# A change to a kernel

A Trainium2 kernel in raw Bass. Each change is traced through the code before it is run; then its result is given, and at the end why.

## The inputs

From the reference program:

~~~python
D_MODEL = 1024
BATCH = 1
SEQ = 256
DEPTH = 2
N_A_LAYERS = DEPTH // 2
N_B_LAYERS = DEPTH - N_A_LAYERS
QB = 128
DA_HEAD_DIM = 64
DA_HEADS = D_MODEL // (2 * DA_HEAD_DIM)
DA_QK = DA_HEADS * 2 * DA_HEAD_DIM
DA_V = DA_HEADS * 2 * DA_HEAD_DIM
DA_IN = 2 * DA_QK + DA_V + DA_V
LAMBDA_INIT = tuple(0.8 - 0.6 * math.exp(-0.3 * l) for l in range(N_A_LAYERS))
SB_HEAD_DIM = 64
SB_HEADS = D_MODEL // SB_HEAD_DIM
SB_W = SB_HEADS * SB_HEAD_DIM
SB_IN = SB_W + SB_W
ROPE_THETA = 500000.0
ROT_DIM = DA_HEAD_DIM // 4
RMS_EPS = 1e-6
N_AB_LAYERS = (DEPTH + 1) // 2
N_C_LAYERS = DEPTH // 2
M_HEADS = 4
M_QK_DIM = 64
M_V_DIM = 128
M_CHUNK = 64
GATE_SOFTCAP = 15.0
G_HEADS = 4
G_K_DIM = 128
G_V_DIM = 128
G_CHUNK = 64
SHORT_CONV = 4
C_HEADS = 8
C_K_DIM = D_MODEL // C_HEADS
C_V_DIM = D_MODEL // C_HEADS
C_CHUNK = 32
D_FF = 2816
FFN_CONV = 3
EPS = 1e-6
M_QK = M_HEADS * M_QK_DIM
M_V = M_HEADS * M_V_DIM
G_QK = G_HEADS * G_K_DIM
G_V = G_HEADS * G_V_DIM
def setup_inputs(seed=0):
    out = dict(first_inputs(seed))
    for name, value in second_inputs(seed + 1).items():
        if name != "x":
            out[name + "_2"] = value
    return out
def setup_inputs(seed=0):
    import zlib
    import numpy as np
    out = dict(_drawn_inputs(seed))
    spreads = {}
    factors = {'a_q_norm': 3.567,
     'a_k_norm': 3.083,
     'a_lk2': 8.0,
     'a_subln': 2.781,
     'kv_norm': 4.094,
     'b_norm': 3.904,
     'norm_gains_2': 3.275,
     'ab_m_norm_2': 8.0,
     'ab_g_a_log_2': 8.0,
     'ab_g_dt_bias_2': 3.098,
     'ab_g_norm_2': 8.0,
     'c_lb_logits_2': 8.0,
     'c_norm_2': 8.0,
     'ffn_conv_b_2': 8.0}
    for name, (base, spread) in spreads.items():
        noise = np.random.default_rng([zlib.crc32(name.encode()), seed]).standard_normal(out[name].shape)
        drawn = base * np.exp(spread * noise) if base else spread * noise
        out[name] = __import__('jax').numpy.asarray(drawn.astype(out[name].dtype))
    for name, factor in factors.items():
        out[name] = (out[name] * factor).astype(out[name].dtype)
    return out
~~~

## The kernel

This version passes the check below. Parts that the changes do not touch are left out, as marked.

~~~python
import itertools
import math
import numpy as np
import concourse.bass as bass
from concourse import mybir
F32 = mybir.dt.float32
F32R = mybir.dt.float32r
I32 = mybir.dt.int32
ALU = mybir.AluOpType
ACT = mybir.ActivationFunctionType
AX = mybir.AxisListType
P = 128
D = 1024
S = 256
ST = S // P
KT = D // P
NC = 512
# ... lines 18 to 27 left out
PK = 2
PIECE = PK * NC
RAW, SPLIT, AHEAD = 6, 3, 2
# ... lines 31 to 33 left out
def _rows():
    at = 0
    for name, n in [("a_norm", 8), ("kv_norm", 8), ("b_norm", 8), ("subln", 1), ("n00", 8), ("n02", 8),
                    ("n10", 8), ("n12", 8), ("m_norm", 4), ("g_norm", 4), ("c_norm", 8), ("lb", 16),
                    ("conv_m", 16)]:
        ROW[name] = at
        at += n
    assert at <= P
# ... lines 42 to 46 left out
CONST = {}
def _const():
    at = 0
    for name, n in [("ident", P), ("causal_neg", P), ("cos", ST * ROT // 2), ("sin", ST * ROT // 2), ("upper", P),
                    ("after", P), ("sb_neg", P), ("neg_ones", P), ("ones", P), ("sb_mask", 3 * P), ("sb_bias", 3 * P),
                    ("levels", P * len(LEVELS)), ("select", 4 * P)]:
        CONST[name] = (at, n)
        at += n
    return at
N_CONST = _const()
FIRST_CONST = CONST["upper"][0]
def constant_table():
    t = np.zeros((P, N_CONST), np.float32)
    r, c = np.arange(P)[:, None], np.arange(P)[None, :]
    def put(name, value):
        at, n = CONST[name]
        t[:, at:at + n] = value
    put("ident", r == c)
    put("upper", r <= c)
    put("after", r > c)
    put("sb_neg", -(r >= c).astype(np.float32))
    put("neg_ones", -1.0)
    put("ones", 1.0)
    put("causal_neg", np.where(c <= r, 0.0, NEG))
    strict = (r < c).astype(np.float32)
    full = np.ones((P, P), np.float32)
    put("sb_mask", np.concatenate([strict, full, strict], 1))
    put("sb_bias", np.where(np.concatenate([strict, full, strict], 1) > 0, 0.0, NEG))
    put("levels", np.concatenate([(r // (2 * n) == c // (2 * n)) & (r // n % 2 == 0) & (c // n % 2 == 1)
                                  for n in LEVELS], 1))
    half = ROT // 2
    inv = np.power(np.float32(ROPE_THETA), -np.arange(half, dtype=np.float32) / np.float32(half))
    ang = np.arange(S, dtype=np.float32)[:, None] * inv.astype(np.float32)[None, :]
    for name, f in (("cos", np.cos), ("sin", np.sin)):
        put(name, f(ang).astype(np.float32).reshape(ST, P, half).transpose(1, 0, 2).reshape(P, -1))
    sel = np.zeros((P, 4, P), np.float32)
    for h in range(4):
        sel[h, h] = 1.0
    put("select", sel.reshape(P, -1))
    return t
PAR = {}
def _par():
    at = 0
    for name, n in [("qk_gain", 2 * DA_DIM), ("lam_in", 4 * DA_DIM), ("gate_bias", 16), ("a_log", 4), ("qk_col", 2)]:
        PAR[name] = (at, n)
        at += n
    return at
N_PAR = _par()
FFN_LAG = 1
def small_parameters(a):
    cols, par = np.zeros((P, 6 * P), np.float32), np.zeros((P, N_PAR), np.float32)
    def put(name, value):
        v = value.reshape(-1, P)
        cols[:, ROW[name]:ROW[name] + v.shape[0]] = v.T
    put("a_norm", a["a_norm"][0])
    put("kv_norm", a["kv_norm"])
    put("b_norm", a["b_norm"][0])
    put("subln", a["a_subln"][0])
    for l in range(2):
        put(f"n{l}0", a["norm_gains_2"][l, 0])
        put(f"n{l}2", a["norm_gains_2"][l, 2])
    put("m_norm", a["ab_m_norm_2"][0])
    put("g_norm", a["ab_g_norm_2"][0])
    put("c_norm", a["c_norm_2"][0])
    put("lb", a["c_lb_logits_2"])
    put("conv_m", a["ab_conv_m_2"][0])
    put("conv_g", a["ab_conv_g_2"][0])
    for l in range(2):
        for tap in range(3):
            put(f"tap{tap}_{l}", a["ffn_conv_w_2"][l, tap])
        put(f"bias_{l}", a["ffn_conv_b_2"][l])
    def across(name, at, value):
        i = PAR[name][0] + at
        par[:, i:i + value.shape[0]] = value
    for i, name in enumerate(("a_q_norm", "a_k_norm")):
        across("qk_gain", i * DA_DIM, a[name][0])
        par[:, PAR["qk_col"][0] + i] = np.tile(a[name][0], 2)
    for i, name in enumerate(("a_lq1", "a_lk1", "a_lq2", "a_lk2")):
        across("lam_in", i * DA_DIM, a[name][0])
    across("gate_bias", 0, a["ab_m_gate_bias_2"][0].reshape(-1))
    across("gate_bias", 8, a["ab_g_dt_bias_2"][0])
    across("a_log", 0, a["ab_g_a_log_2"][0])
    wab = a["ab_w_in_2"][0]
    gates = np.concatenate([wab[:, AB_MG:AB_MG + 8], wab[:, AB_GAB:AB_GAB + 8]], 1)
    return cols, par, np.ascontiguousarray(gates.reshape(KT, P, 16).transpose(1, 0, 2).reshape(P, -1))
A_OUT = [(0, 0), (0, 1), (1, 0), (1, 1), (0, 2), (0, 3), (1, 2), (1, 3)]
def weight_pieces(a):
    pieces = []
    def quarter(w, col, i):
        pieces.append(w[i * PK * P:(i + 1) * PK * P, col:col + NC].reshape(PK, P, NC).transpose(1, 0, 2))
    def chunks(w, first, n):
        for c in range(n):
            for i in range(4):
                quarter(w, first + c * NC, i)
    def out(w):
        for c, i in A_OUT:
            quarter(w, c * NC, i)
    def up(l, j):
        w = a["ffn_w_up_2"][l].reshape(KT, P, 2, D_FF)[:, :, :, j * P:(j + 1) * P]
        for k in (0, KT // 2):
            pieces.append(w[k:k + KT // 2].transpose(1, 2, 0, 3))
    def ffn(l):
        for j in range(FT + FFN_LAG):
            if j < FT:
                up(l, j)
            if j >= FFN_LAG:
                pieces.append(a["ffn_w_down_2"][l, (j - FFN_LAG) * P:(j - FFN_LAG + 1) * P])
    wa, wb, wab, wc = a["a_w_in"][0], a["b_w_in"][0], a["ab_w_in_2"][0], a["c_w_in_2"][0]
    for c in (0, 2, 1, 3, 4, 5, 6, 7):
        chunks(wa, c * NC, 1)
    out(a["a_w_out"][0])
    chunks(a["w_kv"], 0, 2)
    chunks(wb, 0, 2)
    chunks(a["w_kv"], D, 2)
    chunks(wb, D, 2)
    out(a["b_w_out"][0])
    for c in (1, 0, 2):
        chunks(wab, AB_GQKV + c * NC, 1)
    chunks(wab, AB_MQK, 3)
    chunks(wab, AB_GG, 1)
    out(a["ab_w_out_2"][0])
    ffn(0)
    chunks(wc, D, 2)
    chunks(wc, 0, 2)
    chunks(wc, 2 * D, 4)
    chunks(a["c_w_out_2"][0], 0, 2)
    ffn(1)
    return np.stack([p.reshape(P, PIECE) for p in pieces])
class Silent:
    def __getattr__(self, name):
        return self
    def __call__(self, *args, **kwargs):
        return self
class Engine:
    def __init__(self, nc, queue, name):
        self.queue, self.done, self.value = queue, nc.alloc_semaphore(f"{name}_done"), {}
        self.begin(Silent())
    def begin(self, q):
        self.q, self.count, self.met, self.turn = q, 0, {}, 0
    def mark(self, *step):
        self.count += 1
        if step:
            self.value[step] = self.count
        return 1
    def also(self, *step):
        self.value[step] = self.count
    def wait_ge(self, other, *step):
        value = other.value.get(step, 1)
        if self.met.get(other.done.name, 0) < value:
            self.met[other.done.name] = value
            self.q.wait_ge(other.done, value)
def build(nc, a, out):
    pe = Engine(nc, nc.tensor, "pe")
    act = Engine(nc, nc.scalar, "act")
    dve = Engine(nc, nc.vector, "dve")
    pool = Engine(nc, nc.gpsimd, "pool")
    sp = Engine(nc, nc.sync, "sp")
    def sb(name, *shape, dt=F32):
        return nc.alloc_sbuf_tensor(name, [P, *shape], dt)
    raw = [sb(f"raw{i}", PIECE) for i in range(RAW)]
    w_hi = [sb(f"w_hi{i}", PIECE, dt=F32R) for i in range(SPLIT)]
    w_lo = [sb(f"w_lo{i}", PIECE, dt=F32R) for i in range(SPLIT)]
    x_res = sb("x_res", ST, D)
    normed = sb("normed", ST, D)
    big_at = nc.sbuf_base
    big = sb("big", 4 * ST * D)
    feat = sb("feat", 16, S)
    scr_at = nc.sbuf_base
    scr = sb("scr", SCR)
    def over_scr(name, at, *shape):
        return nc.alloc_sbuf_tensor_at(name, [P, *shape], F32R, offset=scr_at + 4 * at)
    def over_big(name, at, *shape):
        return nc.alloc_sbuf_tensor_at(name, [P, *shape], F32R, offset=big_at + 4 * at)
    u_t = (sb("u_hi", KT, S, dt=F32R), over_scr("u_lo", SCR - 2048, KT, S))
    u2_t = (sb("u2_hi", KT, S, dt=F32R), over_scr("u2_lo", SCR - 4096, KT, S))
    y_t = (u2_t[0], u_t[1])
    hid = [(over_scr(f"hid_hi{i}", 2048 + i * 2 * S, S), over_scr(f"hid_lo{i}", 2048 + (2 * i + 1) * S, S))
           for i in range(2)]
    const = sb("const", N_CONST)
    cols = sb("cols", 6 * P)
    post_gain = feat[:, 0:4, :].rearrange("p a b -> p (a b)")
    par = sb("par", N_PAR)
    small = sb("small", 1024)
    gate_w = sb("gate_w", KT, 16)
    psum = nc.alloc_psum_tensor("psum", [P, 8, NC], F32)
    def c_(name, lo=0, hi=None):
        at, n = CONST[name]
        return const[:, at + lo:at + (n if hi is None else hi)]
    def col(name, j=0):
        k = ROW[name]
        return cols[:, k + j:k + j + 1]
    def view(buf, at, *dims):
        n = 1
        for d in dims:
            n *= d
        v = buf[:, at:at + n]
        if len(dims) == 1:
            return v
        names = "abcd"[:len(dims)]
        return v.rearrange(f"p ({' '.join(names)}) -> p {' '.join(names)}",
                           **{m: d for m, d in zip(names[1:], dims[1:])})
    small_at = [0]
    def tiny(*dims):
        n = int(np.prod(dims))
        v = view(small, small_at[0], *dims)
        small_at[0] += n
        assert small_at[0] <= 1024
        return v
    def by_head(v):
        return v.rearrange("p t (h n) -> p t h n", n=P)
    def bank_heads(b, n=1):
        return psum[:, b:b + n, :].rearrange("p b (j n) -> p (b j) n", n=P)
    def blk(j):
        return slice((j % 2) * P, (j % 2 + 1) * P)
    ident = c_("ident")
    in_const, in_rows, in_gain, in_first = (nc.alloc_semaphore(n) for n in ("in_const", "in_rows", "in_gain",
                                                                           "in_first"))
    in_x = [nc.alloc_semaphore(f"in_x{t}") for t in range(ST)]
    in_gate_w, in_post_gain, out_written = (nc.alloc_semaphore(n) for n in ("in_gate_w", "in_post_gain",
                                                                           "out_written"))
    arrived = [nc.alloc_semaphore(f"arrived{i}") for i in range(RAW)]
    n_pieces = a["pieces"].shape[0]
    def act_hi():
        i = act.turn
        act.turn += 1
        if i >= n_pieces:
            return
        act.q.wait_ge(arrived[i % RAW], 16 * (i // RAW + 1))
        if i >= SPLIT:
            act.wait_ge(pe, "used", i - SPLIT)
        act.q.activation(w_hi[i % SPLIT][:, :], raw[i % RAW][:, :], ACT.Copy).then_inc(act.done, act.mark("hi", i))
    def dve_lo():
        i = dve.turn
        dve.turn += 1
        if i >= n_pieces:
            return
        dve.wait_ge(act, "hi", i)
        dve.q.tensor_tensor(w_lo[i % SPLIT][:, :], raw[i % RAW][:, :], w_hi[i % SPLIT][:, :].bitcast(F32),
                            ALU.subtract).then_inc(dve.done, dve.mark("lo", i))
    def pe_take():
        i = pe.turn
        pe.turn += 1
        pe.wait_ge(dve, "lo", i)
        return i, i % SPLIT
    def mm(o, lhs, rhs, start=True, stop=True, loose=False):
        kw = {"skip_group_check": True} if loose else {}
        return pe.q.matmul(o, lhs, rhs, start=start, stop=stop, **kw)
    def mm3(o, lhs, rhs, start, stop):
        (lh, ll), (rh, rl) = lhs, rhs
        mm(o, lh, rh, start, False, True)
        mm(o, lh, rl, False, False, True)
        return mm(o, ll, rh, False, stop, True)
    def tr(o, src, n=P):
        return pe.q.transpose(o, src, ident[0:n, 0:n])
    def pe_quarter(name, c, i, kind, src_t, u, pair, free=()):
        banks = [2 * pair, 2 * pair + 1]
        n, s = pe_take()
        hi, lo = (view(w[s], 0, PK, NC) for w in (w_hi, w_lo))
        pe.wait_ge(dve, u, "lo", i)
        if i == 0:
            for step in free:
                pe.wait_ge(*step)
        for b in range(2):
            for kk in range(PK):
                k = i * PK + kk
                if kind == "tokens":
                    last = mm3(psum[:, banks[b], :], [v[:, k, b * P:(b + 1) * P] for v in src_t],
                               (hi[:, kk, :], lo[:, kk, :]), k == 0, k == KT - 1)
                else:
                    for f in (2 * b, 2 * b + 1):
                        fs = slice(f * P, (f + 1) * P)
                        last = mm3(psum[:, banks[b], (f % 2) * S:(f % 2 + 1) * S], (hi[:, kk, fs], lo[:, kk, fs]),
                                   [v[:, k, :] for v in src_t], k == 0 and f % 2 == 0, k == KT - 1)
            if b == 1:
                last.then_inc(pe.done, pe.mark("used", n))
            elif i == KT // PK - 1:
                last.then_inc(pe.done, pe.mark("half0", name, c))
        if i == KT // PK - 1:
            pe.also("half1", name, c)
    def pe_chunk(name, c, kind, src_t, u, pair, free=()):
        for i in range(4):
            pe_quarter(name, c, i, kind, src_t, u, pair, free)
    def act_token_half(name, c, dst, pair, norm=None):
        act.wait_ge(pe, "half0", name, c)
        scale = 1.0
        if norm:
            act.wait_ge(act, "rstd", norm, 0)
            scale = norm_rstd[norm][0]
        act.q.activation(dst[:, 0], psum[:, 2 * pair, :], ACT.Copy, scale=scale).then_inc(
            act.done, act.mark("ev", name, c))
    def dve_token_half(name, c, dst, pair, norm=None):
        dve.wait_ge(pe, "half1", name, c)
        if norm:
            dve.wait_ge(act, "rstd", norm, 1)
            dve.q.tensor_scalar(dst[:, 1], psum[:, 2 * pair + 1, :], norm_rstd[norm][1], None, ALU.mult).then_inc(
                dve.done, dve.mark("ev", name, c))
        else:
            dve.q.tensor_copy(dst[:, 1], psum[:, 2 * pair + 1, :]).then_inc(dve.done, dve.mark("ev", name, c))
    def act_feature_half(name, c, dst, pair, scale=1.0):
        act.wait_ge(pe, "half0", name, c)
        act.q.activation(dst[:, 0:2, :], psum[:, 2 * pair, :].rearrange("p (f t) -> p f t", f=2), ACT.Copy,
                         scale=scale).then_inc(act.done, act.mark("ev", name, c))
    def dve_feature_half(name, c, dst, pair, scale=1.0):
        dve.wait_ge(pe, "half1", name, c)
        dve.q.tensor_scalar(dst[:, 2:4, :], psum[:, 2 * pair + 1, :].rearrange("p (f t) -> p f t", f=2), scale, None,
                            ALU.mult).then_inc(dve.done, dve.mark("ev", name, c))
    def evicted(name, c):
        return [(act, "ev", name, c), (dve, "ev", name, c)]
    eps1, eps4, eps64 = tiny(1), tiny(1), tiny(1)
    def act_rstd(sums, n, dst, *step, eps=eps1):
        act.wait_ge(pool, "eps")
        act.q.activation(dst, sums, ACT.Ln, scale=1.0 / n, bias=eps).then_inc(act.done, act.mark("ln", *step))
        act.wait_ge(act, "ln", *step)
        act.q.activation(dst, dst, ACT.Exp, scale=-0.5).then_inc(act.done, act.mark("rstd", *step))
    norm_sums = {n: [tiny(1) for _ in range(ST)] for n in ("na", "nb", "n00", "n02", "n10", "n12")}
    norm_rstd = {n: [tiny(1) for _ in range(ST)] for n in norm_sums}
    def act_norm(name, dsts, x_ready):
        sums, rstd = norm_sums[name], norm_rstd[name]
        act.q.preload_act_table_set("natural_log_exp_and_others")
        for t in range(ST):
            if x_ready is None:
                act.q.wait_ge(in_x[t], 16)
            else:
                act.wait_ge(dve, *x_ready, t)
            act.q.activation(normed[:, t, :], x_res[:, t, :], ACT.Square, accum_out=sums[t]).then_inc(
                act.done, act.mark("square", name, t))
            act.wait_ge(act, "square", name, t)
            act_rstd(sums[t], D, rstd[t], name, t)
        act.wait_ge(act, "rstd", name, 1)
        for c in range(2):
            cs = slice(c * NC, (c + 1) * NC)
            act.q.activation(normed[:, 1, cs], x_res[:, 1, cs], ACT.Copy, scale=rstd[1]).then_inc(
                act.done, act.mark("normed1", name, c))
        act_features(name, dsts)
    def dve_norm(name, dsts):
        rstd = norm_rstd[name]
        dve.wait_ge(act, "rstd", name, 0)
        for c in range(2):
            cs = slice(c * NC, (c + 1) * NC)
# ... lines 386 to 391 left out
        sums, rstd = norm_sums[name], norm_rstd[name]
# ... lines 393 to 400 left out
    rms_buf = sb("rms_buf", 2 * S)
    rms_diag, rms_row = view(rms_buf, 0, ST, P), view(rms_buf, S, S)
    def dve_rms_diag(name):
        for t in range(ST):
            dve.wait_ge(act, "rstd", name, t)
            last = dve.q.tensor_scalar(rms_diag[:, t, :], ident, norm_rstd[name][t], None, ALU.mult)
# ... lines 407 to 417 left out
    def dve_feature_rms(name, c, dst, pair, scale, norm):
        dve.wait_ge(dve, "rms_row", norm)
        for b in range(2):
            dve.wait_ge(pe, f"half{b}", name, c)
            last = dve.q.scalar_tensor_tensor(dst[:, 2 * b:2 * b + 2, :],
                                              psum[:, 2 * pair + b, :].rearrange("p (f t) -> p f t", f=2), scale,
                                              rms_row.unsqueeze(1).broadcast_to([P, 2, S]), ALU.mult, ALU.mult)
        last.then_inc(dve.done, dve.mark("ev", name, c))
    def pe_feature(name, src, kk, ready, bank=None):
# ... lines 427 to 429 left out
        for j in range(2):
            for t in range(ST):
                last = tr(psum[:, b, (j * ST + t) * P:(j * ST + t + 1) * P],
                          src[:, t, (2 * kk + j) * P:(2 * kk + j + 1) * P])
        last.then_inc(pe.done, pe.mark("turned", name, kk))
    def act_feature(name, kk, dsts, turned=None, bank=None):
        b = 4 + kk if bank is None else bank
        act.wait_ge(pe, "turned", turned or name, kk)
        for (hi, lo), gain in dsts:
            for j in range(2):
                last = act.q.activation(hi[:, 2 * kk + j, :], psum[:, b, j * S:(j + 1) * S], ACT.Copy,
                                        scale=gain(2 * kk + j) if gain else 1.0)
        last.then_inc(act.done, act.mark("hi", name, kk))
    def dve_feature(name, kk, dsts, bank=None):
        b = 4 + kk if bank is None else bank
        dve.wait_ge(act, "hi", name, kk)
        for (hi, lo), gain in dsts:
            for j in range(2):
                k, x = 2 * kk + j, psum[:, b, j * S:(j + 1) * S]
                if gain:
                    last = dve.q.scalar_tensor_tensor(lo[:, k, :], x, gain(k), hi[:, k, :].bitcast(F32), ALU.mult,
                                                      ALU.subtract)
                else:
                    last = dve.q.tensor_tensor(lo[:, k, :], x, hi[:, k, :].bitcast(F32), ALU.subtract)
        last.then_inc(dve.done, dve.mark(name, "lo", kk))
    def pe_features(name, src, ready, free):
        for kk in range(KT // 2):
            pe_feature(name, src, kk, ready(kk) + free(kk))
# ... lines 458 to 463 left out
    def features_read(name):
        return lambda kk: [(dve, name, "lo", kk)]
# ... lines 466 to 476 left out
        sums, rstd = head_sums[name], head_rstd[name]
# ... lines 478 to 483 left out
            dve.q.tensor_reduce(sums[:, t, :], sq[:, t], AX.X, ALU.add).then_inc(dve.done, dve.mark("sums", name, t))
        dve.wait_ge(act, "rstd", name)
        for t in range(ST):
            dve.wait_ge(dve, "gated", name, t)
            dve.q.tensor_tensor(dst[:, t], dst[:, t], rstd[:, t, :].unsqueeze(2).broadcast_to([P, heads, P]),
                                ALU.mult).then_inc(dve.done, dve.mark("heads", name, t))
    def dve_add(name, c):
        for t in range(ST):
            dst = x_res[:, t, c * NC:(c + 1) * NC]
            dve.wait_ge(pe, f"half{t}", name, c)
            dve.q.tensor_tensor(dst, psum[:, 2 * c + t, :], dst, ALU.add).then_inc(
                dve.done, dve.mark(name, "x", t) if c else dve.mark(name, "x0", t))
    post_sums = {n: tiny(ST) for n in ("ab", "f0", "c", "f1")}
    post_rstd = {n: tiny(ST) for n in post_sums}
    def pool_post_gain(layer, which, *ready):
        for step in ready:
            pool.wait_ge(*step)
        gain = a["norm_gains_2"][layer, which, :].rearrange("(a n) -> a n", a=1).broadcast_to([P, D])
        pool.q.dma_start(post_gain, gain).then_inc(in_post_gain, 16)
    def act_add_normed(name, src, ready):
        act.q.preload_act_table_set("natural_log_exp_and_others")
        for step in ready:
            act.wait_ge(*step)
        for t in range(ST):
            if t == 1:
                act.wait_ge(dve, "times_gain", name, 1)
            act.q.activation(normed[:, t, :], src[:, t, :], ACT.Square, accum_out=post_sums[name][:, t:t + 1]).then_inc(
                act.done, act.mark("square", name, t))
        act.wait_ge(act, "square", name, 1)
        act_rstd(post_sums[name], D, post_rstd[name], name)
    def dve_add_normed(name, src, ready, gains, times_gain):
        for step in ready:
            dve.wait_ge(*step)
        dve.q.wait_ge(in_post_gain, 16 * gains)
        for t in (1, 0):
            if t == 0:
                dve.wait_ge(act, "square", name, 0)
            dve.q.tensor_tensor(times_gain[:, t, :], src[:, t, :], post_gain, ALU.mult).then_inc(
                dve.done, dve.mark("times_gain", name, t))
        dve.wait_ge(act, "rstd", name)
        for t in range(ST):
            dve.wait_ge(dve, "times_gain", name, t)
            dve.q.scalar_tensor_tensor(x_res[:, t, :], times_gain[:, t, :], post_rstd[name][:, t:t + 1], x_res[:, t, :],
                                       ALU.mult, ALU.add).then_inc(dve.done, dve.mark(name, "x", t))
    qk_gain, lam_in = (view(par, PAR[name][0], n, DA_DIM) for name, n in (("qk_gain", 2), ("lam_in", 4)))
    gate_bias, a_log, qk_col = (view(par, *PAR[name]) for name in ("gate_bias", "a_log", "qk_col"))
    def gain_of(name):
        return lambda k: col(name, k)
    def pe_start():
        pe.q.wait_ge(in_first, 32)
        for t in range(ST):
            pe.q.wait_ge(in_x[t], 16)
        for kk in range(4):
            pe_feature("na", x_res, kk, [])
    NA = [(u_t, gain_of("a_norm"))]
    def act_start():
        act.q.dma_start(x_res[:, 0, :], a["x"][0, 0:P, :]).then_inc(in_x[0], 16)
        act.q.dma_start(const[:, 0:FIRST_CONST], a["table"][:, 0:FIRST_CONST]).then_inc(in_first, 16)
        act.q.preload_act_table_set("natural_log_exp_and_others")
        act.q.wait_ge(in_first, 32)
        act_feature("na", 0, NA)
        act_feature("na", 1, NA)
        act_hi()
        act_feature("na", 2, NA)
        act_feature("na", 3, NA)
        act_hi()
        for t in range(ST):
            act.q.wait_ge(in_x[t], 16)
        act_rms("na", None)
    def dve_start():
        dve.q.wait_ge(in_first, 32)
        dve_feature("na", 0, NA)
        dve_feature("na", 1, NA)
        dve_lo()
        dve_feature("na", 2, NA)
        dve_feature("na", 3, NA)
        dve_lo()
    def pool_start():
        pool.q.memset(eps1, EPS)
        pool.q.memset(eps4, 4 * EPS)
        pool.q.memset(eps64, DA_DIM * EPS).then_inc(pool.done, pool.mark("eps"))
    def sp_program():
        sp.q.dma_start(x_res[:, 1, :], a["x"][0, P:2 * P, :]).then_inc(in_x[1], 16)
        sp.q.dma_start(cols[:, 0:8], a["cols"][:, 0:8]).then_inc(in_first, 16)
        for i in range(n_pieces):
            if i == 1:
                for t in range(ST):
                    sp.q.wait_ge(in_x[t], 16)
            if i >= RAW:
                sp.wait_ge(act, "hi", i - RAW)
                sp.wait_ge(dve, "lo", i - RAW)
            sp.q.dma_start(raw[i % RAW][:, :], a["pieces"][i, :, :]).then_inc(arrived[i % RAW], 16)
            if i == 4:
                sp.q.dma_start(par[:, :], a["par"]).then_inc(in_gain, 16)
            elif i == 8:
                sp.q.dma_start(cols[:, 8:], a["cols"][:, 8:]).then_inc(in_rows, 16)
            elif i == 12:
                sp.q.dma_start(const[:, FIRST_CONST:], a["table"][:, FIRST_CONST:]).then_inc(in_const, 16)
            elif i == 16:
                sp.q.dma_start(gate_w[:, :, :].rearrange("p k n -> p (k n)"), a["gate_w"]).then_inc(
                    in_gate_w, 16)
        sp.wait_ge(dve, "f1", "x", 0)
        sp.wait_ge(dve, "f1", "x", 1)
        sp.q.dma_start(out.rearrange("b (t p) n -> p (b t) n", p=P), x_res[:, :, :]).then_inc(out_written, 16)
        sp.q.wait_ge(out_written, 16)
    A_COLS = (0, 2, 1, 3, 4, 5, 6, 7)
    proj = view(big, 0, ST, 4 * D)
    qk_sq = [view(scr, 6 * P + i * 1024, ST, NC) for i in range(2)]
    probs = [view(scr, 2816 + i * 768, 2, 384) for i in range(2)]
    mixed = [view(scr, 4352 + i * 384, 384) for i in range(2)]
    mixed_t = [view(scr, 5120 + i * 384, 384) for i in range(2)]
    rope = [view(scr, 5888 + i * 512, 4, ST, 8, ROT // 2) for i in range(2)]
    ident_r, causal_r = over_scr("ident_r", 6912, P), over_scr("causal_r", 7040, 384)
    head_sq = [view(scr, 6 * P + i * 1024, ST, S) for i in range(2)]
    qk_sum, qk_rstd = tiny(4, ST, 8), tiny(4, ST, 8)
    turns = tiny(2, 4, ST, ROT // 2)
    qt, kt = feat[:, 0:8, :], feat[:, 8:16, :]
    lam_p, lam_s, lam_e, neg_lam, sub_gain = tiny(2, DA_DIM), tiny(2), tiny(2), tiny(1), tiny(1)
    ao_tok = proj[:, :, 0:D]
    av_tok = proj[:, :, 2 * D:3 * D]
    a_gate = proj[:, :, 3 * D:4 * D]
    peak, denom = [[tiny(2, 2) for _ in range(2)] for _ in range(2)]
    inv, ratio = tiny(DA_HEADS, 2, 2), tiny(2, 2)
    ao_sum, ao_rstd = tiny(4, ST, 2), tiny(4, ST, 2)
    bt, bo = psum[:, 2, :], psum[:, 3, :]
    sets = [psum[:, 4:6, :], psum[:, 6:8, :]]
    tile_cols = [slice(0, P), slice(P, 3 * P)]
    A_TURN_BANK = (4, 6, 2, 2)
    def a_chunk(c):
        return proj[:, :, A_COLS[c] * NC:(A_COLS[c] + 1) * NC]
    def a_groups(c):
        return a_chunk(c).rearrange("p t (g d) -> p t g d", d=DA_DIM)
    def a_feat(c):
        at = 4 * A_COLS[c]
        return feat[:, at:at + 4, :]
    def a_pair(c):
        return c if c < 2 else 0
    A_BEFORE = {0: [], 1: [], 2: evicted("A", 0)}
    def a_evicted(c):
        return [(act, "ev", "A", c)] if c >= 6 else evicted("A", c)
    def pe_a_quarter(n):
        c = 3 + n // 4
        pe_quarter("A", c, n % 4, "tokens", u_t, "na", 0, a_evicted(c - 1))
    def act_a_quarter(n):
        act_hi()
        if n % 4 == 3:
            c = 3 + n // 4
            if c < 6:
                act_token_half("A", c, a_chunk(c), 0, "na")
            else:
                for b in range(2):
                    act.wait_ge(pe, f"half{b}", "A", c)
                    last = act.q.activation(a_chunk(c)[:, b], psum[:, b, :], ACT.Silu, scale=norm_rstd["na"][b])
                last.then_inc(act.done, act.mark("ev", "A", c))
                act.q.preload_act_table_set("natural_log_exp_and_others")
    def dve_a_quarter(n):
        dve_lo()
        if n % 4 == 3 and n < 12:
            dve_token_half("A", 3 + n // 4, a_chunk(3 + n // 4), 0, "na")
    def pe_a_turn(c):
        b = A_TURN_BANK[c]
        pe.wait_ge(dve, "A.rope", c)
        if c == 2:
            for step in evicted("A", 1):
                pe.wait_ge(*step)
        elif c == 3:
            pe.wait_ge(act, "A.mixT", 1)
        for t in range(ST):
            for j in range(4):
                last = tr(psum[:, b + t, j * P:(j + 1) * P], a_chunk(c)[:, t, j * P:(j + 1) * P])
        last.then_inc(pe.done, pe.mark("A.turned", c))
    def act_a_square(c):
        for step in evicted("A", c):
            act.wait_ge(*step)
        if c >= 2:
# ... lines 659 to 666 left out
    def act_a_turned(c):
        act.wait_ge(pe, "A.turned", c)
        act.q.activation(a_feat(c)[:, :, 0:P], b4(A_TURN_BANK[c]), ACT.Copy, scale=qk_col[:, c % 2:c % 2 + 1]).then_inc(
# ... lines 670 to 694 left out
    def pe_a_scores(h):
# ... lines 696 to 702 left out
        for c in range(2):
            r = slice(64 * c, 64 * c + 64)
# ... lines 705 to 720 left out
    def pe_a_values(h):
        z, vh = h % 2, slice(h * P, (h + 1) * P)
# ... lines 723 to 733 left out
    def act_a_mixed(h):
# ... lines 735 to 737 left out
        act.q.activation(mixed_t[h % 2], bt[:, 0:3 * P], ACT.Copy).then_inc(act.done, act.mark("A.mixT", h))
# ... lines 739 to 781 left out
    def pair_cols(e):
        return slice(e * S, (e + 1) * S)
# ... lines 784 to 856 left out
    def act_a():
# ... lines 858 to 865 left out
        act.q.activation(ident_r[:, :], ident, ACT.Copy)
        act.q.activation(causal_r[:, 0:P], c_("causal_neg"), ACT.Copy)
        act.q.activation(causal_r[:, P:2 * P], ident, ACT.Copy, scale=0.0)
        act.q.activation(causal_r[:, 2 * P:], c_("causal_neg"), ACT.Copy).then_inc(act.done, act.mark("A.causal"))
# ... lines 870 to 934 left out
    def dve_a_parameters():
        dve.q.wait_ge(in_gain, 16)
        dve.q.wait_ge(in_first, 32)
        for at in (0, 64):
            last = dve.q.memset(qk_col[at:at + ROT, :], 1.0)
# ... lines 940 to 1031 left out
    def pe_nb_feature(kk):
        pe_feature("nb", x_res, kk, [(dve, "ya", "lo", kk)]
# ... lines 1034 to 1096 left out
    def pe_b():
# ... lines 1098 to 1105 left out
        for step in b_evicted(1) + b_evicted(3) + [(dve, "nb2", "lo", 3)]:
            pe.wait_ge(*step)
        for step in range(HP + 3):
            hp = step - 3
            if 0 <= hp < HP:
# ... lines 1111 to 1116 left out
                for c in range(2):
                    vh = slice((2 * hp + c) * 64, (2 * hp + c) * 64 + 64)
# ... lines 1119 to 1132 left out
            if hp < HP:
# ... lines 1134 to 1136 left out
                for c in range(2):
                    r = slice(64 * c, 64 * c + 64)
# ... lines 1139 to 1145 left out
        for n, (c, i) in enumerate(A_OUT):
            pe_quarter("Bo", c, i, "tokens", u2_t, "yb", c, [*evicted("B", 7), (dve, "B.out", HP - 1)])
            if n >= 6:
                for kk in ((0, 1), (2, 3))[n - 6]:
                    pe_feature("n00", x_res, kk, [(dve, "yb", "lo", kk)]
                               + [(dve, "Bo", "x" if kk // 2 else "x0", t) for t in range(ST)])
    def act_b():
        for c in range(4):
            for i in range(4):
                act_hi()
                if c == 0:
                    act.wait_ge(pe, "half1", "Ao", 1)
                    act.wait_ge(dve, "nb", "lo", i)
# ... lines 1159 to 1277 left out
    id4 = ident.unsqueeze(1).broadcast_to([P, 4, P])
# ... lines 1279 to 1299 left out
    def act_gate_w():
        act.q.wait_ge(in_gate_w, 16)
        act.wait_ge(dve, "B.gated", 1)
        act.q.activation(gate_hi[:, :, :], gate_w[:, :, :], ACT.Copy).then_inc(act.done, act.mark("AB.gate_w"))
# ... lines 1304 to 1307 left out
    def pe_gate_rows():
        pe.wait_ge(dve, "AB.gate_w")
        for k in range(KT):
            if k % 2 == 0:
                pe.wait_ge(dve, "n00", "lo", k // 2)
# ... lines 1313 to 1416 left out
    def act_tap3(c):
        tiles, taps, stride, base = CONV[c]
        act.wait_ge(dve, "ev", "AB", c)
        for f in range(4):
            act.q.activation(cv[:, tiles + f, :], raw_cv[c % 2][:, f, :], ACT.Copy,
                             scale=col(taps, 3 * stride + base + f)).then_inc(act.done, act.mark("tap3", c, f))
    def dve_taps_of(c, fs):
        tiles, taps, stride, base = CONV[c]
# ... lines 1425 to 1436 left out
    def act_v_product(n):
        tiles, taps, stride, base = CONV[V_]
# ... lines 1439 to 1443 left out
        for f in range(4):
            last = act.q.activation(taps_out[n % 2][:, f, :], raw_cv[0][:, f, :], ACT.Copy,
# ... lines 1446 to 1458 left out
        tiles = CONV[c][0]
# ... lines 1460 to 1486 left out
    def act_rk():
# ... lines 1488 to 1491 left out
        act.q.activation(ln_rk, ln_rk, ACT.Copy, scale=-0.5).then_inc(act.done, act.mark("AB.ln_rk"))
# ... lines 1493 to 1535 left out
    def dve_at():
        for q in range(2):
# ... lines 1538 to 1543 left out
            dve.q.tensor_tensor(quad(at_, q), quad(at_, q), b4(4 + q), ALU.mult).then_inc(
                dve.done, dve.mark("AB.at", q))
# ... lines 1546 to 1552 left out
    def pe_k_t():
        pe.wait_ge(dve, "AB.at", 1)
# ... lines 1555 to 1594 left out
    def act_yy(i):
        for q in range(2):
            act.wait_ge(pe, "AB.cx", i, q)
            act.q.activation(quad(yy, q), b4(4 + q), ACT.Copy).then_inc(act.done, act.mark("AB.yy", i, q))
# ... lines 1599 to 1618 left out
    def pool_cm(i):
        if i == 0:
            for q in range(2):
                pool.wait_ge(dve, "AB.at", q)
# ... lines 1623 to 1655 left out
    def pe_m_scores(e):
        pe.wait_ge(act, "cv", M_)
        pe.wait_ge(dve, *(("AB.hm", 0) if e else ("AB.dm",)))
        for h in (2 * e, 2 * e + 1):
            r, sc = slice(64 * (h % 2), 64 * (h % 2) + 64), psum[:, h % 2, 0:384]
# ... lines 1661 to 1676 left out
    def dve_m_out(e):
        hs = slice(2 * e, 2 * e + 2)
# ... lines 1679 to 1725 left out
        sums = head_sums["G"][:, t, :]
# ... lines 1727 to 1776 left out
    def act_n(t):
        act.wait_ge(pe, "AB.n", t)
        act.wait_ge(pe, "AB.cx", LAST, 1)
        act.q.activation(v_new[:, t], b4(6), ACT.Copy).then_inc(act.done, act.mark("AB.n", t))
# ... lines 1781 to 1790 left out
    def act_state():
        act.wait_ge(pe, "AB.state")
        act.q.activation(state, b4(7), ACT.Copy).then_inc(act.done, act.mark("AB.state"))
    def act_o0():
        act.wait_ge(pe, "AB.o", 0)
        act.q.activation(o_raw[:, 0], b4(4), ACT.Copy).then_inc(act.done, act.mark("AB.o", 0))
# ... lines 1797 to 1831 left out
    def pe_mix0(n):
        c, i = A_OUT[n]
        free = [(dve, "yab", "lo", 0), (dve, "yab", "lo", 1)] if c == 0 else ab_evicted(6)
        pe_quarter("mix0", c, i, "tokens", u2_t, "yab", c, free)
    def pe_ab():
# ... lines 1837 to 1842 left out
        pe_rms_row("n00", 7, (dve, "n00", "lo", 3))
# ... lines 1844 to 1865 left out
        pe_ss(Q_, 4, (dve, "AB.at", 0))
# ... lines 1867 to 1917 left out
    def act_ab():
# ... lines 1919 to 1922 left out
        for t in range(ST):
            last = act.q.activation(half_rstd[:, t:t + 1], norm_rstd["n00"][t], ACT.Copy, scale=0.5)
# ... lines 1925 to 1970 left out
        act.q.activation(v1[:, 0, :, 0:P], b4(0), ACT.Copy, scale=norm_rstd["n00"][0]).then_inc(
# ... lines 1972 to 2115 left out
    def pool_ab():
# ... lines 2117 to 2138 left out
        pool_post_gain(0, 1, (dve, "yab", "lo", 3))
# ... lines 2140 to 2169 left out
    def pe_up(l, j):
        for part in range(2):
            n, s = pe_take()
            hi, lo = (view(w[s], 0, 2, KT // 2, P) for w in (w_hi, w_lo))
            pe.wait_ge(dve, f"n{l}2", "lo", 2 * part + 1)
# ... lines 2175 to 2179 left out
            for i in range(2):
                for kk in range(KT // 2):
                    k = part * KT // 2 + kk
                    last = mm3(psum[:, j % 2, i * S:(i + 1) * S], (hi[:, i, kk, :], lo[:, i, kk, :]),
# ... lines 2184 to 2209 left out
    def act_gated(l, j):
# ... lines 2211 to 2215 left out
        act.q.activation(hid[j % 2][0][:, :], prod[j % 2], ACT.Copy).then_inc(act.done, act.mark("hid", l, j))
# ... lines 2217 to 2223 left out
    def pe_down(l, j):
        n, s = pe_take()
        pe.wait_ge(dve, "hid", l, j)
        for t in range(ST):
            for c in range(2):
                last = mm3(psum[:, 4 + 2 * t + c, :], [v[:, t * P:(t + 1) * P] for v in hid[j % 2]],
                           [w[s][:, c * NC:(c + 1) * NC] for w in (w_hi, w_lo)], j == 0, j == FT - 1)
# ... lines 2231 to 2264 left out
    for n in LEVELS[1:]:
        at = 2048 if n == 2 else at + 4096 // n
        whole[n] = scr[:, at:at + 2048 // n]
# ... lines 2268 to 2271 left out
    GB = 1024
# ... lines 2273 to 2291 left out
    def act_silu_halves(c):
        for b in range(2):
            act.wait_ge(pe, f"half{b}", "C", c)
            dst = c_dst(c)[:, 2 * b:2 * b + 2, :] if c < 4 else c_dst(c)[:, b]
            src = psum[:, 2 * (c % 2 if c < 4 else 0) + b, :]
            last = act.q.activation(dst, src.rearrange("p (f t) -> p f t", f=2) if c < 4 else src, ACT.Silu)
# ... lines 2298 to 2300 left out
    def c_bank(i, g):
        m = 2 * i + g
        before = ("C.kept", i - 3, g) if m >= 6 else ("C.diag", (m - 2) // 2) if m >= 2 else ("n10", "lo", 3)
# ... lines 2304 to 2320 left out
    def pe_c_level(i, g):
        n = LEVELS[i]
        b, before = c_bank(i, g)
# ... lines 2324 to 2329 left out
        for j in range(8):
            at = GB * g + P * j
            last = mm(psum[:, b, 64 * j:64 * j + 64].rearrange("p (b n) -> p b n", n=n), kd_f[:, at:at + P],
                      qd[:, at:at + P].rearrange("p (b two n) -> p b two n", two=2, n=n)[:, :, 1, :])
        last.then_inc(pe.done, pe.mark("C.level", i, g))
    def pe_c_across(g):
        b, before = c_bank(len(LEVELS), g)
# ... lines 2337 to 2339 left out
        for j in range(4):
            at = GB * g + S * j
            last = mm(psum[:, b, P * j:P * j + P], kd_f[:, at:at + P], qd[:, at + P:at + S])
# ... lines 2343 to 2360 left out
    def dve_c_kept(i, g):
# ... lines 2362 to 2370 left out
        src = psum[:, c_bank(i, g)[0], :].rearrange("p (j b n) -> p j b n", j=8, n=n)
        dve.q.copy_predicated(dst, mask.bitcast(I32).unsqueeze(1).broadcast_to([P, 8, P // (2 * n), n]), src).then_inc(
            dve.done, dve.mark("C.kept", i, g))
    def act_c_kept(i, g):
# ... lines 2375 to 2377 left out
        src = psum[:, c_bank(i, g)[0], :].rearrange("p (j b n) -> p j b n", j=8, n=n)
        for b in range(P // (2 * n)):
            rows_in_block = slice(2 * n * b, 2 * n * b + n)
            last = act.q.activation(group_att(g)[rows_in_block, :, 2 * n * b + n:2 * n * (b + 1)],
                                    src[rows_in_block, :, b, :], ACT.Copy)
        last.then_inc(act.done, act.mark("C.kept", i, g))
    C_STEPS = [(i, g) for i in range(len(LEVELS) + 1) for g in range(2)]
    def pe_c():
# ... lines 2386 to 2404 left out
        for t in range(ST):
# ... lines 2406 to 2408 left out
            for h in range(8):
                o, vh = psum[:, 4 - 2 * t + h // 4, (h % 4) * P:(h % 4 + 1) * P], slice(h * P, (h + 1) * P)
# ... lines 2411 to 2419 left out
    def act_c_gates(g):
        hs = slice(4 * g, 4 * g + 4)
# ... lines 2422 to 2426 left out
    def act_c_gates_end(g):
        hs = slice(4 * g, 4 * g + 4)
        act.wait_ge(act, "C.ln", g)
        act.q.activation(rc[:, hs, :], rc[:, hs, :], ACT.Exp, scale=-1.0).then_inc(act.done, act.mark("C.rc", g))
    def act_c():
# ... lines 2432 to 2448 left out
        for step, (i, g) in enumerate(C_STEPS):
# ... lines 2450 to 2453 left out
            elif i == len(LEVELS):
                act.wait_ge(pe, "C.level", i, g)
                act.q.activation(att1[:, 4 * g:4 * g + 4, :], b4(c_bank(i, g)[0]), ACT.Copy).then_inc(
                    act.done, act.mark("C.att1", g))
        act.wait_ge(pe, "C.o", 0)
        act.q.activation(co[:, 0], bank_heads(4, 2), ACT.Copy).then_inc(act.done, act.mark("C.o"))
# ... lines 2460 to 2469 left out
    def dve_c_k(g):
        hs = slice(4 * g, 4 * g + 4)
# ... lines 2472 to 2478 left out
    def dve_c_q(g):
        hs = slice(4 * g, 4 * g + 4)
# ... lines 2481 to 2487 left out
    def dve_c_diag(g):
        dve.wait_ge(pe, "C.diag", g)
        dve.q.tensor_tensor(group_att(g), bank_heads(2 + 2 * g, 2), ident.unsqueeze(1).broadcast_to([P, 8, P]),
# ... lines 2491 to 2525 left out
    def pool_c():
# ... lines 2527 to 2537 left out
        pool_post_gain(1, 1, (dve, "yc", "lo", 3))
# ... lines 2539 to 2575 left out
    for engine in (pe, act, dve, pool, sp):
        engine.begin(engine.queue)
    all_programs()
def kernel(**inputs):
# ... lines 2580 to 2585 left out
    arrays = {name: np.ascontiguousarray(arr) for name, arr in arrays.items()}
    aps = {name[3:]: nc.dram_tensor(name, arr.shape, mybir.dt.from_np(arr.dtype), kind="ExternalInput").ap()
# ... lines 2588 to 2592 left out
~~~

## The check

Each version is built for the chip and then run in the instruction-level simulator with its race detector on. The run must end, and the outputs must be finite and agree with the reference within bounds. A version can fail by a data race, a semaphore race, a deadlock, NaN or inf, wrong values, a read of memory that it has not written, or a refusal by the build. The simulator fills memory that was never written with NaN and refuses most reads of bytes that still belong to an earlier tile.

## Change 1, to the kernel above

~~~diff
--- before.py
+++ after.py
@@ -297,7 +297,12 @@
         mm(o, lh, rl, False, False, True)
         return mm(o, ll, rh, False, stop, True)
     def tr(o, src, n=P):
-        return pe.q.transpose(o, src, ident[0:n, 0:n])
+        if n < P:
+            return pe.q.transpose(o, src, ident[0:n, 0:n])
+        for at in range(0, P, 32):
+            block = slice(at, at + 32)
+            last = pe.q.transpose(o[:, block], src[block, :], ident[block, block])
+        return last
     def pe_quarter(name, c, i, kind, src_t, u, pair, free=()):
         banks = [2 * pair, 2 * pair + 1]
         n, s = pe_take()
~~~

### Trace

1. The diff has one hunk, in `tr(o, src, n=P)`.
 - `n < P` keeps the old single `pe.q.transpose(o, src, ident[0:n, 0:n])`.
 - For `n == P`, one transpose becomes four, with `at` = 0, 32, 64, 96. Each writes `o[:, block]` (PSUM, up to 128 partitions by 32 columns) and reads `src[block, :]` and `ident[block, block]`. Only the last instruction is returned, so it alone receives a caller's `then_inc`. No semaphore, buffer or bank is added.

2. Are the values right? A transpose computes `in.T @ identity`. With `at=32`, the input is [32, 128] on partitions 32..63, the identity operand is `ident[32:64, 32:64]`, and `put("ident", r == c)` makes that an exact 32×32 identity. The result is [128, 32], equal to `src[32:64, :].T`, placed at columns 32..63 of `o`. The four pieces cover columns 0..127 once each. Column j of the whole transpose is row j of `src`, so the arithmetic closes as correct.

3. Are shapes and operands legal? Both SBUF operands start at the same partition, 0, 32, 64 or 96, and span 32 partitions. The Trainium skill's TensorE page names exactly those row starts as tile positions. Output starts at the partition of `o`, in one bank, as fp32. If `src` has fewer than 128 columns, `o` has fewer partitions and `o[:, block]` still slices its columns. Nothing printed points to a refusal.

4. Are the sources ready? `pe_start` waits `in_first` to 32 and both `in_x[t]` to 16 before `pe_feature("na", x_res, kk, [])`. `ident` is column range 0..127 of `const`, loaded by `const[:, 0:FIRST_CONST]`, before `upper`. The four slices read only bytes the old call read. This closes with those waits.

5. Does one `then_inc` on the last piece cover all? `pe_feature` ends with `last.then_inc(pe.done, pe.mark("turned", name, kk))`. `mark` counts once per attached increment, and the number of increments is unchanged. The TensorE page says that MATMULs complete in program order, including packed tiles, so a reader waiting on the last piece finds the earlier pieces done. The count and the consumer side close.

6. Do the has_written bits matter? Each piece is a fresh write to its own columns. Clearing bits over the bank does not clear data, and no piece accumulates on another. Earlier, `pe_feature` already put four transposes side by side in one bank. This closes for values.

7. Do the four pieces conflict with one another in PSUM? Trip j=0, t=0 of `pe_feature("na", x_res, 0, [])`, with `b` of 4 by the consumer's `4 + kk`:
 - piece 0: row tile 0, bank 4, columns 0..31, all four partition quadrants;
 - piece 1: row tile 32, bank 4, columns 32..63, the same quadrants;
 - pieces 2 and 3: row tiles 64 and 96, again bank 4 and the same quadrants.
 
 Disjoint columns do not separate them, since the bank by quadrant is the unit. The row is set by where the operands start, so these K=32 instructions occupy different row groups, and the TensorE page says such matmuls run concurrently, starting about 4 ns apart. The Trainium skill's PSUM page says that different row tiles cannot access one PSUM bank at the same time, that software must synchronise them, and that such writes raise the collision error. Completion in program order does not keep them from overlapping.

8. Is there a wait between them? The loop body is only the `pe.q.transpose(...)` call: no `then_inc`, no `pe.wait_ge`, no other instruction. The old call used all 128 rows, so successive calls held the full array and were not separate row tiles. A middle trip (t=1, columns 128..255) repeats the pattern, and the seam from piece 3 (row 96) to the next call's piece 0 (row 0) is also unordered. The last trip, j=1, t=1, does the same in columns 384..511.

9. Does the surrounding code treat row tiles differently? `pe_m_scores` uses `r = slice(64 * (h % 2), ...)` with `psum[:, h % 2, 0:384]`: its two row halves go to banks 0 and 1. That is the separation `tr` now lacks. `pe_a_turn` also calls `tr` with the default n, four `j` per bank `b + t`, and meets the same conflict later.

10. Weighing: values, shapes, readiness and the single increment close. The fault is unordered writes by different row tiles into one bank and quadrants, first met at the opening transposes in `pe_start`, before any later use. It is present at every full-size `tr`. The forecast is a PSUM bank conflict reported as a data race.

Verdict before the run: it fails with a data race (chance of passing: 12 in 100).

### Result

The version failed with a data race.

~~~text
PsumBankConflict: PSUM bank conflict (core 0): PE WRITE(psum) and the earlier PE WRITE(psum) both use PSUM bank 4, partitions 0-31, and nothing orders them: the earlier instruction is PE instruction #1 and engine PE is only synchronized with PE instructions through #0. PSUM collision: two Tensor Engine matmuls from different row tiles (stationary operands at SBUF partitions 0 and 32, tiling mode 32x128) write the same PSUM bank quadrant (partitions 0-127 and 0-127) without ordering. The PE array runs different row tiles of one tiling mode concurrently; on trn2 this is NRT error 1004 (PSUM_COLLISION) at 4 or more fp32 columns per matmul and silently wrong sums at 1-2 columns.
Prior Instruction I-62 :  PE Matmult wait:S[in_x1]>=16 out=[dt.float32@psum_set+2048:[[4096, 128], [1, 32]]] in=[dt.float32@const_set:[[3104, 32], [1, 32]], dt.float32@x_res_set:[[2048, 32], [1, 128]]] start_tensor_calc=True stop_tensor_calc=True is_transpose=True tile_size=(32, 128) tile_position=(0, 0) 
Current Instruction I-63 :  PE Matmult out=[dt.float32@psum_set+2080:[[4096, 128], [1, 32]]] in=[dt.float32@const_set+99360:[[3104, 32], [1, 32]], dt.float32@x_res_set+65536:[[2048, 32], [1, 128]]] start_tensor_calc=True stop_tensor_calc=True is_transpose=True tile_size=(32, 128) tile_position=(32, 0) 
~~~

## Trying a fix

Step 7 found this fault, and step 8 the seam between calls. I-62 and I-63 are pieces 0 and 1: row tiles at partitions 0 and 32, PSUM offsets 2048 and 2080, both bank 4. Pieces need completion waits, and calls must meet on one row tile.

~~~diff
--- before.py
+++ after.py
@@ -297,10 +297,15 @@
         mm(o, lh, rl, False, False, True)
         return mm(o, ll, rh, False, stop, True)
+    tr_rows = [0, 32, 64, 96]
     def tr(o, src, n=P):
         if n < P:
             return pe.q.transpose(o, src, ident[0:n, 0:n])
-        for at in range(0, P, 32):
+        for at in tr_rows:
             block = slice(at, at + 32)
             last = pe.q.transpose(o[:, block], src[block, :], ident[block, block])
+            if at != tr_rows[-1]:
+                last.then_inc(pe.done, pe.mark())
+                pe.q.wait_ge(pe.done, pe.count)
+        tr_rows.reverse()
         return last
     def pe_quarter(name, c, i, kind, src_t, u, pair, free=()):
~~~

Each change of row tile inside tr now follows a wait on the piece before it. Reversing the order makes the next call begin on the row tile where the last one ended, so queue order suffices at the seam. Three increments per call raise pe.done, but mark renumbers every later step in both passes. The remaining risk is a left-out matmul on few rows that shares a bank with a transpose and has no wait between them. Chance of passing: 83 in 100.

The patched version passed the check.

The check confirms the ordering, both at the waits in `tr` and at the seams made by `tr_rows.reverse()`, though neither was run alone; the patched version was not run on a chip. The patch cures the fault and keeps the four 32-row pieces. It gives up their overlap within a call. The forecast's risk from left-out matmuls on few rows did not show. No other printed place needs mending.

## Why change 1 failed

The deciding rule is that different row tiles of one tiling mode may not write one PSUM bank and quadrant without ordering; the PSUM page of the Trainium skill states it. Before the change, each full-size call was one transpose over all 128 rows, so successive calls had no separate row tiles to overlap.

A chip would be harmed too: the PSUM page reports error 1004, measured, at 4 or more fp32 columns per matmul, and each piece has 32. This kernel was not run on a chip.

The trace in hindsight. Steps 7 and 8 decided it, and the failing run bears them out for the first pair of pieces. The seam that step 8 names was not reached in that run; the patched version orders it by starting each call on the row tile where the last one ended.

Two places rested on left-out lines. Step 7 took `b` for `pe_feature` from the consumer's `4 + kk`, which the message confirms for the first trip. Step 9 read a row split into `pe_m_scores`, though the lines that use `r` are not printed; its claim about banks 0 and 1 follows from `psum[:, h % 2, 0:384]`, but the contrast stays open.

The failing run stopped before the later trips in step 8 and the conflict in `pe_a_turn`, so neither was seen to fail. The patched version ran to the end with the same four slices and agreed with the reference, which supports the values argued in steps 2 and 6. It does not test step 5's single increment for four pieces, because the patch adds an increment and a wait after each of the first three.

To carry over. When a matmul or transpose is cut into pieces on different row tiles, such as those starting at partitions 0, 32, 64 and 96, check that pieces of different row tiles of one tiling mode do not write one PSUM bank and quadrant without ordering, at the seam between two calls as well. Successive pieces on the same row tile need no wait, as at the patch's seams. Disjoint columns and in-order completion do not make it safe.
